# A change to a kernel

A Trainium2 kernel in raw Bass. Each change is traced through the code before it is run; then its result is given, and at the end why.

## The inputs

From the reference program:

~~~python
D_MODEL = 2048
BATCH = 1
SEQ = 512
DEPTH = 1
DEC_BATCH = 1
DEC_SEQ = 32
PAST_LEN = 512
CHUNK = 64
CONV_DIM = D_MODEL // 2
CONV_WIDTH = 31
GLA_HEADS = 4
GLA_DK = D_MODEL // 16
GLA_DV = D_MODEL // 8
GLA_RANK = 16
GLA_TAU = 16.0
QK_DIM = GLA_HEADS * GLA_DK
V_DIM = GLA_HEADS * GLA_DV
IN_COLS = 2 * CONV_DIM + 2 * QK_DIM + 2 * V_DIM + GLA_RANK
PEER_HEADS = 8
PEER_NKEYS = 128
PEER_TOPK = 16
PEER_DKEY = 256
PEER_BLOCK = 128
N_EXPERTS = PEER_NKEYS * PEER_NKEYS
LN_EPS = 1e-5
ALPHA = (2.0 * DEPTH) ** 0.25
BETA = (8.0 * DEPTH) ** -0.25
kernel_name = 'hymba_conformer_gla_peer_stream'
_drawn_inputs = setup_inputs
def setup_inputs(seed: int = 0) -> dict:
    key = jax.random.key(seed)
    ks = jax.random.split(key, 24)
    nrm = lambda i, shape, s: jax.random.normal(ks[i], shape, jnp.float32) * s
    dsc = D_MODEL ** -0.5
    w_in = jnp.concatenate([
        nrm(0, (DEPTH, D_MODEL, CONV_DIM), dsc * BETA),
        nrm(1, (DEPTH, D_MODEL, CONV_DIM), dsc),
        nrm(2, (DEPTH, D_MODEL, 2 * QK_DIM), dsc),
        nrm(3, (DEPTH, D_MODEL, V_DIM), dsc * BETA),
        nrm(4, (DEPTH, D_MODEL, V_DIM + GLA_RANK), dsc),
    ], axis=-1)
    return {
        'x_prompt': nrm(5, (BATCH, SEQ, D_MODEL), 1.0),
        'x_sample': nrm(6, (DEC_BATCH, DEC_SEQ, D_MODEL), 1.0),
        'state_conv': nrm(7, (DEPTH, DEC_BATCH, CONV_WIDTH - 1, CONV_DIM), 0.5),
        'state_gla': nrm(8, (DEPTH, DEC_BATCH, GLA_HEADS, GLA_DK, GLA_DV), 0.5),
        'w_in': w_in,
        'conv_w': nrm(9, (DEPTH, CONV_WIDTH, CONV_DIM), CONV_WIDTH ** -0.5),
        'conv_b': nrm(10, (DEPTH, CONV_DIM), 0.02),
        'conv_ln_g': 1.0 + nrm(11, (DEPTH, CONV_DIM), 0.02),
        'conv_ln_b': nrm(12, (DEPTH, CONV_DIM), 0.02),
        'gla_gate_w': nrm(13, (DEPTH, GLA_RANK, QK_DIM), GLA_RANK ** -0.5),
        'gla_gate_b': 1.0 + nrm(14, (DEPTH, QK_DIM), 0.1),
        'gla_norm_g': 1.0 + nrm(15, (DEPTH, V_DIM), 0.02),
        'w_out': nrm(16, (DEPTH, D_MODEL, D_MODEL), dsc * BETA),
        'ln1_g': 1.0 + nrm(17, (DEPTH, D_MODEL), 0.02),
        'ln1_b': nrm(18, (DEPTH, D_MODEL), 0.02),
        'peer_w_query': nrm(19, (DEPTH, D_MODEL, PEER_HEADS * PEER_DKEY), dsc),
        'peer_sub_keys': nrm(20, (DEPTH, PEER_HEADS, 2, PEER_NKEYS, PEER_DKEY // 2), (PEER_DKEY // 2) ** -0.5),
        'peer_u': nrm(21, (DEPTH, N_EXPERTS, D_MODEL), dsc),
        'peer_v': nrm(22, (DEPTH, N_EXPERTS, D_MODEL), BETA),
        'ln2_g': 1.0 + nrm(23, (DEPTH, D_MODEL), 0.02),
        'ln2_b': jax.random.normal(jax.random.fold_in(key, 99), (DEPTH, D_MODEL), jnp.float32) * 0.02,
    }
def setup_inputs(seed=0):
    import zlib
    import numpy as np
    out = dict(_drawn_inputs(seed))
    spreads = {}
    factors = {'conv_ln_g': 3.089,
     'conv_ln_b': 3.152,
     'gla_norm_g': 3.164,
     'ln2_g': 2.882,
     'ln2_b': 2.846}
    for name, (base, spread) in spreads.items():
        noise = np.random.default_rng([zlib.crc32(name.encode()), seed]).standard_normal(out[name].shape)
        drawn = base * np.exp(spread * noise) if base else spread * noise
        out[name] = __import__('jax').numpy.asarray(drawn.astype(out[name].dtype))
    for name, factor in factors.items():
        out[name] = (out[name] * factor).astype(out[name].dtype)
    return out
~~~

## The kernel

This version passes the check below. Parts that the changes do not touch are left out, as marked.

~~~python
from contextlib import ExitStack
import numpy as np
import concourse.bass as bass
from concourse import mybir
from concourse.alu_op_type import AluOpType as ALU
F32 = mybir.dt.float32
F32R = mybir.dt.float32r
BF16 = mybir.dt.bfloat16
U32 = mybir.dt.uint32
I32 = mybir.dt.int32
ACT = mybir.ActivationFunctionType
AX = mybir.AxisListType.X
P = 128
TP, TS = 512, 32
T = TP + TS
TH = T // 2
TQ = T // 4
D = 2048
KT = D // P
CONV, CW = 1024, 31
CT = CONV // P
# ... lines 22 to 24 left out
HEADS, DK, DV, RANK = 4, 128, 256, 16
TAU = 16.0
CH = 64
NC = TP // CH
PH, NKEY, TOPK = 8, 128, 16
# ... lines 30 to 65 left out
class Counts:
# ... lines 67 to 80 left out
    def lag(self, ins, sem):
        self.inc(ins, sem)
        v = self.value(sem)
        if not (isinstance(v, int) and v <= 1):
# ... lines 85 to 87 left out
class _Loop:
    def __init__(self, c, n, per):
        self.c, self.n, self.per = c, n, {s.name: k for s, k in per.items()}
    def __enter__(self):
        self.fori = self.c.eng.Fori(0, self.n)
        reg = self.fori.__enter__()
        self.before = dict(self.c.base)
        self.c.loops.append((reg, self.per))
        return reg
    def __exit__(self, *e):
        self.c.loops.pop()
        if e[0] is None:
# ... lines 100 to 104 left out
def program(nc, xT, w_in, w_f, w_out, w_q, u_t, v_t, conv_state, conv_w, conv_vec, gla_state,
            gate_w, gate_b, norm_g, ln_vec, sub_keys, ident_in, iota_in, masks_in,
            y_out, conv_p, conv_s, gla_p, gla_s, g_dram, h_dram, yf_dram, hf_dram):
    ctx = ExitStack()
    with ctx:
# ... lines 110 to 112 left out
        def sem(name):
            return ctx.enter_context(nc.semaphore(name))
        ROW = T * 4
# ... lines 116 to 118 left out
        TILE = KT * P * 4
# ... lines 120 to 127 left out
        wraw = at("wraw", [P, 2, KT, P], F32, R0)
        wh = at("wh", [P, 2, KT, P], F32R, R0 + 2 * TILE)
        wl = at("wl", [P, 2, KT, P], F32R, R0 + 4 * TILE)
# ... lines 131 to 178 left out
        skT = at("skT", [P, 2 * PH, P], F32, M0 + 2 * ROW)
# ... lines 180 to 205 left out
        r_f = at("r_f", [TS, SLOTS], F32, S0 + 17184)
        fold = at("fold", [P, TS], F32, S0 + 17696)
        zeros = at("zeros", [P, 4, TD], F32, S0)
        s_ids = at("s_ids", [P, SLOTS], U32, S0 + 17824)
        s_hid = at("s_hid", [P, SLOTS], U32, S0 + 18336)
        s_gate = at("s_gate", [P, SLOTS], F32, S0 + 18848)
        s_h = at("s_h", [P, SLOTS], F32, S0 + 19360)
        s_w = at("s_w", [P, SLOTS], F32, S0 + 19872)
        s_tok = at("s_tok", [P, 1], F32, S0 + 20384)
        hb = at("hb", [P, 2, 2, T], F32, M0)
        Wh = [at(f"Wh{v}", [P, EG, TD], F32R, X0 + v * 2 * EG * ROWD) for v in range(2)]
        Wl = [at(f"Wl{v}", [P, EG, TD], F32R, X0 + v * 2 * EG * ROWD + EG * ROWD) for v in range(2)]
        G0 = X0 + 4 * EG * ROWD
        gath = [at(f"gath{v}", [P, D], F32, G0 + v * D * 4) for v in range(3)]
        y_x = at("y_x", [P, D], F32, G0 + 3 * D * 4)
        HG = G0 + 4 * D * 4
        assert M0 + 4 * ROW <= HG and HG + EG * ROWD <= M0 + 4 * ROW + 2 * HK * TH * 4
        y_sp = at("y_sp", [P, D], F32, HG + EG * ROWD)
        assert HG + EG * ROWD + D * 4 <= M1
        acc = at("acc", [P, KT, T], F32, M1)
        gt = at("gt", [P, EG, TD], F32, S0)
        hg = at("hg", [P, EG, TD], F32, HG)
        wt = at("wt", [P, 2, TD], F32, S0 + EG * ROWD)
        assert (EG + 2) * ROWD <= 15520
        fsum1 = at("fsum1", [P, T], F32, M0)
        fsum2 = at("fsum2", [P, T], F32, M0 + ROW)
        fsq = [at(f"fsq{u}", [P, T], F32, M0 + (2 + u) * ROW) for u in range(2)]
        XT = HK * TH * 4
        t1h, t1l, t2h = [at(n, [P, HK, TH], F32R, M0 + 4 * ROW + j * XT) for j, n in enumerate(("t1h", "t1l", "t2h"))]
        t2l, t4h, t4l = [at(n, [P, HK, TH], F32R, M1 + j * XT) for j, n in enumerate(("t2l", "t4h", "t4l"))]
        xt_raw = at("xt_raw", [P, HK, TH], F32, M1 + 3 * XT)
        wraw2 = at("wraw2", [P, KT, P], F32, M1 + 3 * XT)
        assert 4 * ROW + 3 * XT == KT * ROW and 4 * XT == KT * ROW
        ps = ctx.enter_context(nc.psum_tensor("ps", [P, 8, 512], F32))
        x_in = [sem(f"x_in{i}") for i in range(4)]
        consts_in, wf_in, keys_in = sem("consts_in"), sem("wf_in"), sem("sub_keys_in")
        w_in_s = [sem("w_slot0_in"), sem("w_slot1_in")]
        whi, wlo = sem("w_hi_split"), sem("w_lo_split")
        mm = sem("tile_mm_done")
        x_hi, x_lo = sem("x_hi_split"), sem("x_lo_split")
        f_mm, f_out, z_out, ones_set = sem("f_mm"), sem("f_out"), sem("z_out"), sem("ones_set")
        dve, act = sem("dve_step"), sem("act_step")
        gz_mm, soft, gz_ra, gz_rd = sem("gate_mm"), sem("softplus"), sem("gate_read_act"), sem("gate_read_dve")
        vt_mm, vt_out, kt_mm, kt_out = sem("v_turned"), sem("v_out"), sem("k_turned"), sem("k_out")
        dist_s, decay_s, qke, sc_mm, sc_out = (
            sem("distances"), sem("decays"), sem("qk_decayed"), sem("score_mm"), sem("score_out"))
        qb_s, kd_s, p_mm, p_out, o_mm, o_out, rs_mm, head_out = (
            sem("q_from_start"), sem("k_to_end"), sem("kv_mm"), sem("states"), sem("o_mm"), sem("o_out"),
            sem("rms_mm"), sem("head_done"))
        gs_in, st_out = sem("gla_state_in"), sem("gla_state_out")
        cst_in, cst_out = sem("conv_state_in"), sem("conv_state_out")
        sg_s, glu_s, yf_s, csq_s, csq_u, yf_st, cst_s, cmean_mm, stat_s, ycn_s, ysilu_s, mixh_s, mix_s, mixc_s = (
            sem("gate_sigmoid"), sem("glu_done"), sem("conv_done"), sem("conv_square"),
            sem("conv_square_used"), sem("conv_stored"),
            sem("conv_sums"), sem("conv_mean_mm"), sem("conv_stats_moved"), sem("conv_normed"),
            sem("conv_silu"), sem("mix_hi"), sem("head_mix_ready"),
            sem("conv_mix_ready"))
        tap_s, hf_st, hf_in = sem("conv_tap"), sem("head_stored"), sem("heads_back")
        yf_in = [sem("conv_back0"), sem("conv_back1")]
        r_s, rsq_s, rsq_u, rst_s, rmean_mm, x2n_s, x2a_s, x2h_s, x2_s, sc_set = (
            sem("residual_ready"), sem("residual_square"), sem("residual_square_used"), sem("norm1_sums"),
            sem("norm1_mean_mm"), sem("x2_normed"), sem("x2_scaled"), sem("x2_hi"), sem("x2_ready"),
            sem("score_pad_set"))
        inv_s, root_s = sem("inverse_variance"), sem("inverse_deviation")
        q_out, s_mm, s_out, topk_s, gd_s, ge_s, picks_s = (
            sem("q_out"), sem("key_scores"), sem("key_scores_out"), sem("head_picked"), sem("gate_diff"),
            sem("gate_exp"), sem("picks_ready"))
        zero_set, g_zero, g_ids, g_put, pk_s = (
            sem("zeros_set"), sem("g_cleared"), sem("g_indices"), sem("g_scattered"), sem("rest_packed"))
        h_st = [sem("h_stored0"), sem("h_stored1")]
        g_in = [sem(f"g_pair{q}_in") for q in range(EG // 2)]
        h_in = [sem(f"h_pair{q}_in") for q in range(EG // 2)]
        h_out, w_s, y_add = sem("gelu_out"), sem("w_pair_ready"), sem("y_added")
# ... lines 279 to 309 left out
        NZ, NCV, NO, NQ = 6 * HEADS, 2 * CT, KT, 2 * PH
        A_OUT, A_Q, A_U = NZ + NCV, NZ + NCV + NO, NZ + NCV + NO + NQ
        BLK = 10
        assert BLK * HEADS == A_OUT and 2 * HEADS == CT
        A_V = A_U + KU
        D0 = A_V
        halves = [slice(h * TH, (h + 1) * TH) for h in range(2)]
        e_state, e_sample = NPAD + TP, NPAD + TP + NPAD
        LAST = HEADS - 1
        def n_conv(c):
            return A_OUT - 4 if c == CT - 1 else BLK * (c // 2) + 2 * (c % 2)
        def n_head(h, j):
            return BLK * h + 4 + j - (2 if h == LAST and j < 4 else 0)
# ... lines 323 to 336 left out
        def f(ap):
            return ap.bitcast(F32)
        def raw(t, half):
            w = (wraw[:, 1], wraw[:, 0], wraw2[:])[t % 3]
# ... lines 341 to 343 left out
        def x_part(a, c, h):
            return a[:, c * HK:(c + 1) * HK, halves[h]]
# ... lines 346 to 352 left out
        def hblk(i, r, h):
            return hb[:, i % 2, r, halves[h]]
        block = ctx.enter_context(nc.Block())
        @block.sync
        def _(sp):
            def load(dst, src, s):
                sp.dma_start(dst, src).then_inc(s, 16)
            def tile(src, u):
                load(wraw[:, u], src, w_in_s[u])
            def pairs(w):
                return w.rearrange("(n u) p k c -> n u p k c", u=2)
            load(x_raw[:, 0:4], xT[:, 0:4], x_in[0])
            load(wf_raw[:], w_f, wf_in)
            tile(pairs(w_in)[0, 0], 0)
            for i in range(1, 4):
                load(x_raw[:, 4 * i:4 * i + 4], xT[:, 4 * i:4 * i + 4], x_in[i])
            tile(pairs(w_in)[0, 1], 1)
            for dst, src in ((ident, ident_in), (iota, iota_in), (cvec, conv_vec), (gb, gate_b), (ng, norm_g),
                             (lvec, ln_vec), (masks, masks_in), (gw, gate_w), (cwt, conv_w)):
                load(dst[:], src, consts_in)
            def stream(src, n0, i0, i1):
                s = pairs(src)
                with sp.Fori(0, i1 - i0) as i:
                    for u in range(2):
                        sp.wait_ge(wlo, i * 2 + (n0 + u - 1))
                        tile(s[bass.ds(i + i0, 1), u].rearrange("o p k c -> (o p) k c"), u)
            i_last = BLK * LAST // 2
            stream(w_in, 2, 1, i_last + 1)
            for i, p in enumerate((i_last + 2, i_last + 3, i_last + 1, i_last + 4)):
                for u in range(2):
                    sp.wait_ge(wlo, 2 * (i_last + 1 + i) + u - 1)
                    tile(pairs(w_in)[p, u], u)
            stream(w_out, A_OUT, 0, NO // 2)
            s = pairs(w_q)
            for u in range(2):
                sp.wait_ge(wlo, A_Q + u - 1)
                tile(s[0, u], u)
            sp.wait_ge(mm, A_Q)
            load(skT[:], sub_keys, keys_in)
            for u in range(2):
                sp.wait_ge(wlo, A_Q + 2 + u - 1)
                tile(s[1, u], u)
            for k in range(KT):
                sp.wait_ge(x2a_s, k + 1)
                load(x2_dram[:, k], x2t[k % NX][:], x2_st[k % NX])
            stream(w_q, A_Q + 4, 2, NQ // 2)
            us = u_t.rearrange("(g n) p k c -> g n p k c", n=EG)
            v_src = v_t.rearrange("(g i) j (d e) c -> g i d j e c", i=EG, d=2)
            v_dst = v_rows.rearrange("(g e j) (i d c) -> g i d j e c", e=EG, j=P, i=EG, d=2)
            def v_rows_in(g, m):
                for d in range(2):
                    to = v_dst[g, m, d] if isinstance(g, int) else v_dst[bass.ds(g, 1), m, d].rearrange("o j e c -> (o j) e c")
                    fr = v_src[g, m, d] if isinstance(g, int) else v_src[bass.ds(g, 1), m, d].rearrange("o j e c -> (o j) e c")
                    load(to, fr, rows_in)
            with sp.Fori(0, KU // EG) as g:
                for m in range(EG):
                    sp.wait_ge(wlo, g * EG + (A_U + m - 1))
                    tile(us[bass.ds(g, 1), m].rearrange("o p k c -> (o p) k c"), m % 2)
                    v_rows_in(g, m)
            for t in range(2 * NP):
                if t < 2:
                    sp.wait_ge(wlo, A_U + KU - t)
                elif t == 2:
                    sp.wait_ge(xt_lo, 4)
                else:
                    kind = 4 if (t - 3) % 2 else 3
                    sp.wait_ge(op_lo, n_op(kind, (t - 3) // 2) + 1)
                g, m = (KU + t) // EG, (KU + t) % EG
                load((wraw[:, 1], wraw[:, 0], wraw2[:])[t % 3], us[g, m], pair_in[t % 3])
                v_rows_in(g, m)
            vs = v_t.rearrange("(g n) p k c -> g n p k c", n=EG)
            def g_pair(g, q):
                a = g_rows[g] if isinstance(g, int) else g_rows[bass.ds(g, 1)].rearrange("o j e t -> (o j) e t")
                load(gt[:, 2 * q:2 * q + 2], a[:, 2 * q:2 * q + 2], g_in[q])
            def h_pair(g, q):
                a = h_dense[g, q] if isinstance(g, int) else h_dense[bass.ds(g, 1), q].rearrange("o p u t -> (o p) u t")
                load(hg[:, 2 * q:2 * q + 2], a, h_in[q])
            def v_tile_in(g, m):
                sp.wait_ge(dlo, g * EG + (A_V + m - 1 - D0))
                tile(vs[g, m] if isinstance(g, int) else vs[bass.ds(g, 1), m].rearrange("o p k c -> (o p) k c"), m % 2)
# ... lines 433 to 444 left out
            def acc_load(j):
                load(acc[:, 4 * j:4 * j + 4], x2_dram[:, 4 * j:4 * j + 4], acc_in[j])
# ... lines 447 to 466 left out
                    g_pair(2, m - 6)
            def v_group_in(g, last=False):
                for m in range(EG):
                    v_tile_in(g, m)
                    if m < 2:
                        used(g, m + 2)
                        g_pair(g + 1, m + 2)
                    elif m < 6:
                        h_pair(g + 1, m - 2)
                    elif not last:
                        used(g + 1, m - 6)
                        g_pair(g + 2, m - 6)
            with sp.Fori(1, NG - 2) as g:
                v_group_in(g)
            v_group_in(NG - 2, True)
            for m in range(EG):
                v_tile_in(NG - 1, m)
            for k in range(0, KT, 2):
                sp.wait_ge(n2_out, k + 2)
                sp.dma_start(y_out[:, k:k + 2], acc[:, k:k + 2]).then_inc(y_st, 16)
            sp.wait_ge(y_st, 16 * (KT // 2))
        @block.gpsimd
        def _(pool):
            nc.gpsimd.memset(ones[:], 1.0).then_inc(ones_set, 1)
            def lo(n, u, freed):
                pool.wait_ge(whi, n + 1)
                if freed is not None:
                    pool.wait_ge(mm, freed)
                for k in range(0, KT, 4):
                    part = slice(k, k + 4)
                    ins = nc.gpsimd.tensor_tensor(wl[:, u, part], wraw[:, u, part], f(wh[:, u, part]), ALU.subtract)
                ins.then_inc(wlo, 1)
            for u in range(2):
                lo(u, u, None)
            def lo_pairs(i0, i1):
                with pool.Fori(i0, i1) as i:
                    for u in range(2):
                        lo(i * 2 + u, u, i * 2 + (u - 1))
            lo_pairs(1, A_OUT // 2 + 1)
            for c in range(CT):
                pool.wait_ge(mixh_s, c + 5)
                nc.gpsimd.tensor_tensor(ml[:, c], yf[:, c], f(mh[:, c]), ALU.subtract).then_inc(mixc_s, 1)
            lo_pairs(A_OUT // 2 + 1, A_Q // 2)
            lo(A_Q, 0, A_Q - 1)
            pool.wait_ge(rst_s, 1)
            lo(A_Q + 1, 1, A_Q)
            for k in range(KT):
                pool.wait_ge(x2h_s, k + 1)
                nc.gpsimd.tensor_tensor(xl[:, k], x2t[k % NX][:], f(xh[:, k]), ALU.subtract).then_inc(x2_s, 1)
            lo_pairs(A_Q // 2 + 1, D0 // 2)
            def column(a, x, s):
                return a[:, s:s + 1] if s < SLOTS else x[:, s - SLOTS:s - SLOTS + 1]
            def v_gather(s):
                if s >= 3:
                    pool.wait_ge(slot_s, s - 2)
                nc.gpsimd.indirect_dma_start(
                    gath[s % 3][:], None, v_rows,
                    bass.IndirectOffsetOnAxis(ap=column(s_ids, x_ids, s), axis=0)).then_inc(sv_in[s % 3], 16)
            def h_gather(s):
                nc.gpsimd.indirect_dma_start(
                    column(s_h, x_h, s), None, h_elem,
                    bass.IndirectOffsetOnAxis(ap=column(s_hid, x_hid, s), axis=0)).then_inc(sh_in[s // HB], 16)
            pool.wait_ge(g_ids, 1)
            r_gate = picks[0:TS, 0, REST].rearrange("p h k -> p (h k)")
            for b in range(NB):
                to, fr = slice(b * TS, (b + 1) * TS), slice(b * XSLOTS, (b + 1) * XSLOTS)
                for dst, src in ((x_ids, r_ids), (x_hid, r_hid), (x_gate, r_gate)):
                    nc.gpsimd.dma_start(dst[to], src[:, fr]).then_inc(pk_s, 16)
            pool.wait_ge(g_zero, 16 * 2 * NG)
            pool.wait_ge(pk_s, 16 * 3 * NB)
            def put(idx, gate):
                nc.gpsimd.indirect_dma_start(
                    g_elem, bass.IndirectOffsetOnAxis(ap=idx, axis=0), gate, None,
                    compute_op=ALU.add).then_inc(g_put, 16)
            for h in range(PH):
                if h:
                    pool.wait_ge(g_put, 16 * PUTS * h)
                for k in range(TOPK):
                    c = h * TOPK + k
                    for tt in G_TILES:
                        put(g_idx[:, tt, c:c + 1], picks[:, 0, tt, h, k:k + 1])
            pool.wait_ge(ids_s, 1)
            pool.wait_ge(rows_in, 16 * 2 * NKEY)
            pool.wait_ge(prod, NOPS)
            for v in range(2):
                pool.wait_ge(h_st[v], 32 * (NKEY // 4))
            for s in range(HB):
                h_gather(s)
            for s in range(ALL):
                v_gather(s)
                if s + HB < ALL:
                    h_gather(s + HB)
            pool.wait_ge(root_s, HEADS + 4)
            for i, k in enumerate(POOL_K):
                nc.gpsimd.tensor_tensor(acc[:, k], acc[:, k], fsum1[:], ALU.subtract).then_inc(n2_pool, 1)
                pool.wait_ge(n2_pool, 2 * i + 1)
                nc.gpsimd.tensor_tensor(acc[:, k], acc[:, k], fsum2[:], ALU.mult).then_inc(n2_pool, 1)
        @block.tensor
        def _(pe):
            mat = nc.tensor.matmul
            def job(u, n, ah, al, out, waits, first_k=None, ks=range(KT), begin=True, end=True, split=None):
                if begin:
                    s, v = split or (wlo, n + 1)
                    pe.wait_ge(s, v)
                    for s, v in waits:
                        pe.wait_ge(s, v)
                for k in ks:
                    if first_k:
                        first_k(k)
                    for w, m in ((wh, ah), (wh, al), (wl, ah)):
                        for h in range(2):
                            ins = mat(out[:, h], w[:, u, k], m[:, k, halves[h]],
                                      start=(begin and k == ks[0] and w is wh and m is ah),
                                      stop=(end and k == ks[-1] and w is wl))
                if end:
                    ins.then_inc(mm, 1)
            pe.wait_ge(wf_in, 16)
            for k in range(KT):
                if k % 4 == 0:
                    pe.wait_ge(x_in[k // 4], 16)
                for h in range(2):
                    ins = mat(ps[0:RANK, 4 + h, 0:TH], wf_raw[:, k], x_raw[:, k, halves[h]],
                              start=(k == 0), stop=(k == KT - 1))
            ins.then_inc(f_mm, 1)
            def mean_mm(s1, s2, b, wait, value, done):
                pe.wait_ge(wait, value)
                for j, s in enumerate((s1, s2)):
                    for i in range(2):
                        ins = mat(ps[:, b + 2 * j + i, 0:TH], ones[:], s[:, halves[i]], start=True, stop=True)
                ins.then_inc(done, 1)
            def quarter_sums(s, bank, j, first=True, last=True):
                for q in range(4):
                    ins = mat(ps[32 * q:32 * q + 32, bank, j * TQ:(j + 1) * TQ], ones[:, 0:32], s[:, quarter(q)],
                              start=first, stop=last)
                return ins
            def norm_mm(s1, s2, bank, wait, value, done):
                pe.wait_ge(wait, value)
                quarter_sums(s1, bank, 0)
                quarter_sums(s2, bank, 1).then_inc(done, 1)
                for i in range(2):
                    ins = mat(yr(0)[:, i], ones[:], s1[:, halves[i]], start=True, stop=True)
                ins.then_inc(done, 1)
            def spread(dev, n, to):
                pe.wait_ge(root_s, n)
                for q in range(4):
                    ins = mat(to[:, q // 2, q % 2 * TQ:(q % 2 + 1) * TQ],
                              ident[:, 32 * q:32 * q + 1].to_broadcast([P, P]), dev, start=True, stop=True)
                ins.then_inc(q_spread, 1)
            def conv_waits(c, gate):
                if c == CT - 1:
                    return [(z_out, 6 * LAST + 3 + gate)]
# ... lines 618 to 620 left out
            def conv_piece(h, i):
                c, gate, q = 2 * h + 2 + i // 8, i // 4 % 2, i % 4
                if h == LAST:
                    if i < 8:
                        head_job(h, 4 + i // 4, ks=range(4 * q, 4 * q + 4), begin=(q == 0), end=(q == 3))
                    return
                if c == CT - 1:
                    head_job(LAST, gate, ks=range(4 * q, 4 * q + 4), begin=(q == 0), end=(q == 3))
                    return
                job(gate, n_conv(c) + gate, xh, xl, zr(gate), conv_waits(c, gate),
                    ks=range(4 * q, 4 * q + 4), begin=(q == 0), end=(q == 3))
            def head_job(h, j, **part):
                if h == LAST and j not in (2, 3):
# ... lines 634 to 636 left out
                job(j % 2, n_head(h, j), xh, xl, zr(j % 2), w, **part)
            def vg_pieces(h, i):
                j, q = 2 + i // 2, i % 2
                if h == LAST and j >= 4:
                    c, gate = CT - 1, j - 4
                    job(gate, n_conv(c) + gate, xh, xl, zr(gate), conv_waits(c, gate),
                        ks=range(8 * q, 8 * q + 8), begin=(q == 0), end=(q == 1))
                    return
                head_job(h, j, ks=range(8 * q, 8 * q + 8), begin=(q == 0), end=(q == 1))
            def gates(h):
                pe.wait_ge(f_out, 1)
                pe.wait_ge(consts_in, 16 * 9)
                if h:
                    pe.wait_ge(inv_s, h)
                for i in range(2):
                    ins = mat(ps[:, 4 + i, 0:TH], gw[:, h], flr[:, halves[i]], start=True, stop=True)
                ins.then_inc(gz_mm, 1)
            def gla(h):
                if h < LAST:
# ... lines 656 to 658 left out
                for l in range(7):
# ... lines 660 to 668 left out
                    for c, t0, n in chunks:
# ... lines 670 to 672 left out
                        ins = mat(ps[0:n, bank, col:col + n], a[:, t0:t0 + n], m[:, t0:t0 + n],
# ... lines 674 to 698 left out
                for c in range(NC):
                    ins = mat(ps[:, 4 + c // 2, (c % 2) * DV:(c % 2 + 1) * DV], kdN[:, c], vN[:, c],
# ... lines 701 to 704 left out
                mat(ps[:, 4, 0:DV], kdN[0:TS, NC], vN[0:TS, NC], start=True, stop=True).then_inc(p_mm, 1)
# ... lines 706 to 710 left out
                def o_scores(v):
                    for c, t0, n in chunks:
                        mat(o_ps(v, c, t0, n), vN[0:n, c, v * P:(v + 1) * P], scT[0:n, c, 0:n],
                            start=(c == 0 or (c == NC and v == 0)), stop=False)
                def o_states(v):
                    for c, t0, n in chunks[1:]:
                        ins = mat(o_ps(v, c, t0, n), state[:, c % NC, v * P:(v + 1) * P], qe[1][:, t0:t0 + n],
# ... lines 718 to 728 left out
                if h == LAST:
# ... lines 730 to 737 left out
                for i in range(2):
                    for v in range(2):
                        ins = mat(ps[:, 4 + i, 0:TH], ones[:], ke[v][:, halves[i]], start=(v == 0), stop=(v == 1))
                ins.then_inc(rs_mm, 1)
                for i in range(8, 16):
                    if h + 1 == LAST and i == 12:
                        gates(LAST)
# ... lines 745 to 747 left out
            for c in range(2):
                for gate in range(2):
                    job(gate, n_conv(c) + gate, xh, xl, zr(gate), conv_waits(c, gate))
            for h in range(HEADS):
                if h < LAST:
# ... lines 753 to 757 left out
                else:
                    pe.wait_ge(mixc_s, k + 1)
            pe.wait_ge(z_out, NZ)
            for k in range(CT, KT, 2):
                for u in range(2):
                    job(u, A_OUT + u, mh, ml, zr(u), [(stat_s, 1)], w_out_k, ks=range(k, k + 2),
                        begin=(k == CT), end=False)
            for k in range(CT - 4):
                for u in range(2):
                    job(u, A_OUT + u, mh, ml, zr(u), [], w_out_k, ks=range(k, k + 1), begin=False, end=False)
            for u in range(2):
                job(u, A_OUT + u, mh, ml, zr(u), [], w_out_k, ks=range(CT - 4, CT), begin=False)
            with pe.Fori(1, NO // 2) as i:
                for u in range(2):
                    job(u, i * 2 + (A_OUT + u), mh, ml, zr(u), [(r_s, i * 2 + (u - 1))])
            norm_mm(sum1, sum2, QB, rst_s, 1, rmean_mm)
            spread(tmp[1][:, 0:TQ], HEADS + 2, yr(1))
            def x2_k(k):
                pe.wait_ge(x2_s, k + 1)
            def q_job(u, n):
                job(u, n + A_Q, xh, xl, zr(u), [(q_out, n - 1)])
            def key_scores(u, n):
                pe.wait_ge(q_out, n + 1)
                if not (isinstance(n, int) and n < 2):
                    pe.wait_ge(s_out, n - 1)
                for tt, (t0, m) in enumerate(TOPK_TILES):
                    o_ps = ps[0:m, 4 + 2 * u, tt * P:tt * P + P] if tt < 4 else ps[0:m, 5 + 2 * u, 0:P]
                    key = skT[:, n] if isinstance(n, int) else skT[:, bass.ds(n, 1)].rearrange("p o c -> p (o c)")
                    ins = mat(o_ps, qT[:, u, t0:t0 + m], key, start=True, stop=True)
                ins.then_inc(s_mm, 1)
            for k in range(KT - 6):
                for u in range(2):
                    job(u, A_Q + u, xh, xl, zr(u), [(r_s, NO)], x2_k, ks=range(k, k + 1), begin=(k == 0), end=False)
            for u in range(2):
                job(u, A_Q + u, xh, xl, zr(u), [], x2_k, ks=range(KT - 6, KT), begin=False)
            pe.wait_ge(keys_in, 16)
            key_scores(0, 0)
            with pe.Fori(1, NQ // 2) as i:
                q_job(0, i * 2)
                key_scores(1, i * 2 - 1)
                q_job(1, i * 2 + 1)
                key_scores(0, i * 2)
            key_scores(1, NQ - 1)
            pe.wait_ge(q_out, NQ)
            with pe.Fori(0, KU // 4) as i:
                for w in range(4):
                    n = i * 4 + w
                    job(w % 2, n + A_U, xh, xl, zr(w % 2), [(h_out, n + 1)])
            def product(kind, ready, waits, bh, bl, q):
                pe.wait_ge(op_lo, ready)
                for s, v in waits:
                    pe.wait_ge(s, v)
                ah, al = op_part(wh, q), op_part(wl, q)
                for k in range(HK):
                    for w, m in ((ah, bh), (ah, bl), (al, bh)):
                        ins = mat(bank(kind), w[:, k], m[:, k], start=(k == 0 and w is ah and m is bh),
                                  stop=(k == HK - 1 and w is al))
                ins.then_inc(prod, 1)
            def pair(i, first=False):
                n = [n_op(kind, 0) + 1 if first else i * 7 + j for j, kind in enumerate((1, 2, 4, 5, 6, 3, 7))]
                product(1, n[0], [] if first else [(blk_sum, i * 7 - 6)],
                        x_part(xh, 0, 0), x_part(xl, 0, 0), op_slot(1, 0))
                product(2, n[1], [(h_out, KU + 1)] if first else [(blk_sum, i * 7 - 5)],
                        x_part(xh, 1, 0), x_part(xl, 1, 0), op_slot(2, 0))
                if not first:
                    product(4, n[2], [(blk_sum, i * 7 - 3)], t4h[:], t4l[:], op_slot(4, 0))
                product(5, n[3], [(h_out, KU + 2), (xt_lo, 1)] if first else [(blk_sum, i * 7 - 1)],
                        t1h[:], t1l[:], op_slot(5, 0))
                product(6, n[4], [(part_s, i + 1)] + ([(xt_lo, 2)] if first else []),
                        t2h[:], t2l[:], op_slot(6, 0))
                product(3, n[5], [] if first else [(blk_sum, i * 7)],
                        x_part(xh, 1, 1), x_part(xl, 1, 1), op_slot(3, 0))
                product(7, n[6], [(xt_lo, 4)] if first else [],
# ... lines 831 to 833 left out
            with pe.Fori(1, NP) as i:
                pair(i)
            product(4, NOPS, [(blk_sum, 7 * NP - 3)], t4h[:], t4l[:], op_slot(4, NP - 1))
            def v_products(v, u, d, e, out, begin, end):
                for w, m in ((wh, Wh[v]), (wh, Wl[v]), (wl, Wh[v])):
                    ins = mat(out, w[:, u, d * EG + e], m[:, e],
                              start=(begin and e == 0 and w is wh and m is Wh[v]),
                              stop=(end and e == EG - 1 and w is wl))
                return ins
            def v_out(i, u, d):
                k = 2 * u + d if isinstance(i, int) and i == 0 else None
                return (ps[:, KEEP[k], 0:TD], True) if k in KEEP else (yd(u, d), False)
            def v_tile(g, v, i, u):
                pe.wait_ge(dlo, (g * EG + (A_V + u + 1 - D0)) + i * 2)
                pe.wait_ge(w_s, g * (EG // 2) + EG // 2)
                for d in range(2):
                    pe.wait_ge(y_add, g * KT + (i * 4 + (2 * u + d + 1)))
                    out, kept = v_out(i, u, d)
                    for e in range(EG):
                        ins = v_products(v, u, d, e, out, not kept or (isinstance(g, int) and g == 0),
                                         not kept or (isinstance(g, int) and g == NG - 1))
                    ins.then_inc(mm, 1)
            def v_tiles(g, v, i0):
                with pe.Fori(i0, EG // 2) as i:
# ... lines 858 to 874 left out
            v_group(1, 1)
            with pe.Fori(1, NG // 2 - 1) as g:
                for v in range(2):
                    v_group(g * 2 + v, v)
            pe.wait_ge(blk_sum, 7 * NP)
            for m in range(EG):
                v_tile(NG - 2, 0, m // 2, m % 2)
                if m < 4:
                    if m == 0:
                        pe.wait_ge(y_sp_s, 1)
                    else:
                        pe.wait_ge(y_sp_u, m)
                    for j in range(4):
                        k = 4 * m + j
                        ins = nc.tensor.transpose(ps[:, TURN, j * P:(j + 1) * P], y_sp[:, k * P:(k + 1) * P], ident[:])
                    ins.then_inc(y_turn, 1)
                if m == EG - 2:
                    pe.wait_ge(y_sp_u, 4)
                    pe.wait_ge(y_sp_s, 2)
                    for k in range(KT):
                        ins = mat(ps[:, TURN, k * TS:(k + 1) * TS], y_x[:, k * P:(k + 1) * P], fold[:],
                                  start=True, stop=True)
                    ins.then_inc(y_turn, 1)
            v_group(NG - 1, 1)
            norm_mm(fsum1, fsum2, QB, n2_st, 1, n2_mm)
            spread(fsq[1][:, 0:TQ], HEADS + 3, yr(1))
            spread(fsq[1][:, 0:TQ], HEADS + 3, zr(0))
        @block.scalar
        def _(a):
            C = Counts(a)
            go = nc.scalar.activation
            def hi(n, u, freed):
                a.wait_ge(w_in_s[u], n * 8 + (16 - 8 * u))
                if freed is not None:
                    a.wait_ge(mm, freed)
                go(wh[:, u], wraw[:, u], ACT.Copy).then_inc(whi, 1)
            a.sem_inc(h_out, 2)
            for i in range(4):
                a.wait_ge(x_in[i], 16)
                go(xh[:, 4 * i:4 * i + 4], x_raw[:, 4 * i:4 * i + 4], ACT.Copy).then_inc(x_hi, 1)
            hi(0, 0, None)
            hi(1, 1, None)
            a.wait_ge(f_mm, 1)
            go(parts(flr[:]), ps[0:RANK, 4:6, 0:TH], ACT.Copy).then_inc(f_out, 1)
            a.wait_ge(consts_in, 16 * 9)
            def root(buf, n):
                a.wait_ge(inv_s, n + 1)
                go(buf[:], buf[:], ACT.Sqrt).then_inc(root_s, 1)
            def root_quarters(buf, n):
                a.wait_ge(inv_s, n + 1)
                go(buf, buf, ACT.Sqrt).then_inc(root_s, 1)
            def gla_state_in(h):
                a.dma_start(state[:, 0], gla_state[:, h]).then_inc(gs_in, 16)
            gla_state_in(0)
            a.wait_ge(x_lo, 4)
            a.dma_start(cst[:], conv_state).then_inc(cst_in, 16)
            def conv_value(c):
                n = n_conv(c)
                a.wait_ge(mm, n + 1)
                hi(n + 2, 0, None)
            def conv_gate(c):
                n, e = n_conv(c) + 1, c % 2
                a.wait_ge(mm, n + 1)
                if c >= 2:
                    a.wait_ge(yf_s, c - 1)
                go(ext[:, e, NPAD:NPAD + TH], ps[:, 2, 0:TH], ACT.Sigmoid)
                go(ext[:, e, NPAD + TH:e_state], ps[:, 3, 0:TP - TH], ACT.Sigmoid)
                go(ext[:, e, e_sample:EXT], ps[:, 3, TP - TH:TH], ACT.Sigmoid).then_inc(sg_s, 1)
                hi(n + 2, 1, None)
            def conv_square(c):
# ... lines 945 to 952 left out
            def evict(h, j, rounds=True):
# ... lines 954 to 959 left out
                go(parts(z[:, j]), zr(j % 2), ACT.Silu if j >= 4 else ACT.Copy,
                   scale=DK ** -0.5 if j == 0 else 1.0).then_inc(z_out, 1)
                if rounds:
                    hi(n + 2, j % 2, n + 1)
            def decay(h, l):
                a.wait_ge(dist_s, 7 * h + l + 1)
                n = TP if l == 0 else T
                go(dist[l % 2][:, 0:n], dist[l % 2][:, 0:n], ACT.Exp, scale=1.0 / TAU).then_inc(decay_s, 1)
            def gla(h):
# ... lines 969 to 975 left out
                C.done(go(qe[0][:], qe[0][:], ACT.Exp, scale=-1.0), act)
# ... lines 977 to 989 left out
                go(qe[0][:], bcum[:], ACT.Exp, scale=1.0 / TAU).then_inc(decay_s, 1)
# ... lines 991 to 995 left out
                go(dist[0][:], dist[0][:], ACT.Exp, scale=1.0 / TAU).then_inc(decay_s, 1)
# ... lines 997 to 1001 left out
                go(vN[:, 0:NC].rearrange("p (b c) v -> p b (c v)", c=2), ps[0:CH, 4:8, :], ACT.Copy).then_inc(vt_out, 1)
                a.wait_ge(vt_mm, 2 * h + 2)
                go(vN[0:TS, NC], ps[0:TS, 4, 0:DV], ACT.Copy).then_inc(vt_out, 1)
                a.wait_ge(kt_mm, h + 1)
                go(kdN[:, 0:NC].rearrange("p (b c) v -> p b (c v)", c=4), ps[0:CH, 4:6, :], ACT.Copy)
                go(kdN[0:TS, NC], ps[0:TS, 6, 0:P], ACT.Copy).then_inc(kt_out, 1)
# ... lines 1008 to 1021 left out
                for v in range(2):
                    go(z[:, 2 + v, 0:TP], ps[:, 4 + v, :], ACT.Copy)
                    go(ke[v][:, 0:TP], ps[:, 4 + v, :], ACT.Square)
                go(z[:, 2:4, TP:T], ps[:, 6, 0:2 * TS].rearrange("p (v t) -> p v t", v=2), ACT.Copy)
# ... lines 1026 to 1052 left out
            for i in range(0, CT, 2):
                if i == CT - 2:
                    a.wait_ge(head_out, HEADS)
                go(mh[:, CT + i:CT + i + 2], hf[:, i:i + 2], ACT.Copy).then_inc(mixh_s, 1)
            for c in range(CT + 1):
                if c < CT:
                    a.wait_ge(ycn_s, c + 1)
                    go(yf[:, c], yf[:, c], ACT.Silu, scale=cvec[:, 1, c:c + 1],
                       bias=cvec[:, 2, c:c + 1]).then_inc(ysilu_s, 1)
                if c:
                    a.wait_ge(ysilu_s, c)
                    go(mh[:, c - 1], yf[:, c - 1], ACT.Copy).then_inc(mixh_s, 1)
            def mix_tile(i, t0, u):
                a.wait_ge(mm, i * 2 + (t0 + u + A_OUT + 1))
                hi(i * 2 + (t0 + u + A_OUT + 2), u, None)
# ... lines 1068 to 1083 left out
            def x2_scale(k):
                a.wait_ge(x2n_s, k + 1)
                go(x2t[k % NX][:], x2t[k % NX][:], ACT.Identity, scale=lvec[:, 0, k:k + 1],
                   bias=lvec[:, 1, k:k + 1]).then_inc(x2a_s, 1)
            def x2_round(k):
                a.wait_ge(x2a_s, k + 1)
                go(xh[:, k], x2t[k % NX][:], ACT.Copy).then_inc(x2h_s, 1)
# ... lines 1091 to 1098 left out
            def q_evict(u, n, hi_next):
                a.wait_ge(mm, n + (A_Q + 1))
                if not (isinstance(n, int) and n < 2):
                    a.wait_ge(s_mm, n - 1)
                go(parts(qT[:, u]), zr(u), ACT.Copy).then_inc(q_out, 1)
                if hi_next:
                    hi(n + (A_Q + 2), u, None)
            def score_evict(n, slot, first=False):
# ... lines 1107 to 1109 left out
                go(sc[:, slot, 0:4].rearrange("p q k -> p (q k)"), ps[:, 4 + 2 * (slot % 2), :], ACT.Copy)
                go(sc[0:TS, slot, 4], ps[0:TS, 5 + 2 * (slot % 2), 0:P], ACT.Copy).then_inc(s_out, 1)
# ... lines 1112 to 1115 left out
            with a.Fori(1, NQ // SC - 1) as i:
# ... lines 1117 to 1132 left out
            def x_sum_hi(to, n):
                a.wait_ge(xt_s, n)
                go(to, xt_raw[:], ACT.Copy).then_inc(xt_hi, 1)
            def op_round(kind, i):
                freed, q = op_freed(kind, i), op_slot(kind, i)
                if freed is None:
# ... lines 1139 to 1146 left out
                go(op_part(wh, q), op_src(kind, i), ACT.Copy).then_inc(op_hi, 1)
# ... lines 1148 to 1175 left out
            for i in range(NP):
# ... lines 1177 to 1179 left out
                go(hblk(i, 0, 0), bank(1), ACT.Copy).then_inc(part_s, 1)
# ... lines 1181 to 1192 left out
            for e in range(EG):
                a.wait_ge(wp0_s, e + 1)
                go(Wh[0][:, e], wt[:, e % 2], ACT.Copy).then_inc(wh0_s, 1)
# ... lines 1196 to 1199 left out
            def w_round(g, v, q):
                a.wait_ge(wp_s, g * (EG // 2) + (EG // 2 + q + 1))
                go(Wh[v][:, 2 * q:2 * q + 2], wt[:], ACT.Copy).then_inc(wh_s, 1)
# ... lines 1203 to 1207 left out
            with a.Fori(0, (NG - 2) // 2) as i:
# ... lines 1209 to 1221 left out
            go(parts(fsum1[:]), yr(0), ACT.Copy, scale=1.0 / D)
            root_quarters(fsq[1][:, 0:TQ], HEADS + 2)
            a.wait_ge(q_spread, 5)
            go(parts(fsum2[:]), zr(0), ACT.Copy).then_inc(root_s, 1)
            for k in range(KT):
# ... lines 1227 to 1230 left out
                go(acc[:, k], acc[:, k], ACT.Identity, scale=lvec[:, 2, k:k + 1],
# ... lines 1232 to 1239 left out
        def _(v_):
# ... lines 1241 to 1245 left out
            v_.sem_inc(y_add, AHEAD)
            C.base[y_add.name] = AHEAD
            v_.sem_inc(rsq_u, 1)
# ... lines 1249 to 1259 left out
            v_.wait_ge(consts_in, 16 * 9)
# ... lines 1261 to 1264 left out
            def gla(h):
                q, k, c1 = z[:, 0], z[:, 1], 2 * h + (h < LAST)
                if h == LAST:
# ... lines 1268 to 1271 left out
                if h < LAST:
# ... lines 1273 to 1313 left out
                end = bcum[:, 0:TP].rearrange("p (c t) -> p c t", c=NC)
                tt_(dist[0][:, 0:TP].rearrange("p (c t) -> p c t", c=NC),
                    end[:, :, CH - 1:CH].to_broadcast([P, NC, CH]), end, ALU.subtract)
# ... lines 1317 to 1329 left out
                if h == LAST:
                    glu(CT - 1)
                conv_end(c1)
                if h == LAST:
# ... lines 1334 to 1347 left out
                if h == HEADS - 1:
# ... lines 1349 to 1351 left out
                    v_.sem_inc(cst_s, 1)
# ... lines 1353 to 1355 left out
                if h == LAST:
# ... lines 1357 to 1429 left out
            for h in range(HEADS):
                if h < LAST:
# ... lines 1432 to 1458 left out
            with C.loop(NO // 2, {dve: 4, r_s: 2, rsq_u: 2}) as i:
                for u in range(2):
                    n = bass.ds(i * 2 + u, 1)
                    v_.wait_ge(mm, i * 2 + (A_OUT + u + 1))
# ... lines 1463 to 1467 left out
            v_.sem_inc(rst_s, 1)
# ... lines 1469 to 1471 left out
            for ks in [(0,)] + [(k, k + 1) for k in range(1, KT - 1, 2)] + [(KT - 1,)]:
                for k in ks:
# ... lines 1474 to 1477 left out
                for k in ks:
                    v_.wait_ge(dve, C.value(dve) - (k != ks[-1]))
# ... lines 1480 to 1580 left out
            def op_low(kind, i, n):
                v_.wait_ge(op_hi, n + 1)
                q = op_slot(kind, i)
                C.inc(tt_(op_part(wl, q), op_src(kind, i), f(op_part(wh, q)), ALU.subtract), op_lo)
# ... lines 1585 to 1632 left out
            def v_lo_first(n):
                v_.wait_ge(whi, A_V + n + 1)
                C.inc(tt_(wl[:, n], wraw[:, n], f(wh[:, n]), ALU.subtract), dlo)
# ... lines 1636 to 1645 left out
            def add_pair(n):
# ... lines 1647 to 1659 left out
                v_.sem_inc(y_add, 1)
                C.base[y_add.name] += 1
            def add_y(n, d):
                if n < (NG - 1) * EG and 2 * (n % EG) + d in KEEP:
                    v_.sem_inc(y_add, 1)
# ... lines 1665 to 1676 left out
            def v_lo_split(n):
                v_.wait_ge(whi, A_V + n + 1)
                v_.wait_ge(mm, A_V + 2 * n - 2)
                C.inc(tt_(wl[:, n % 2], wraw[:, n % 2], f(wh[:, n % 2]), ALU.subtract), dlo)
# ... lines 1681 to 1711 left out
            for s in (wp_s, wh_s, w_s):
                v_.sem_inc(s, EG // 2)
# ... lines 1714 to 1722 left out
            for n in range((NG - 1) * EG):
                g, m = n // EG, n % EG
                if n == (NG - 2) * EG:
                    v_.wait_ge(slot_s, SLOTS)
                    v_.sem_inc(y_sp_s, 1)
# ... lines 1728 to 1732 left out
                if n == (NG - 2) * EG + EG - 2:
                    v_.wait_ge(slot_s, ALL)
                    v_.sem_inc(y_sp_s, 1)
# ... lines 1736 to 1760 left out
            v_.sem_inc(n2_st, 1)
# ... lines 1762 to 1777 left out
def kernel(x_prompt, x_sample, state_conv, state_gla, w_in, conv_w, conv_b, conv_ln_g, conv_ln_b,
# ... lines 1779 to 1795 left out
    ins = {
# ... lines 1797 to 1811 left out
        "sub_keys": np.ascontiguousarray(
# ... lines 1813 to 1835 left out
~~~

## The check

Each version is built for the chip and then run in the instruction-level simulator with its race detector on. The run must end, and the outputs must be finite and agree with the reference within bounds. A version can fail by a data race, a semaphore race, a deadlock, NaN or inf, wrong values, a read of memory that it has not written, or a refusal by the build. The simulator fills memory that was never written with NaN and refuses most reads of bytes that still belong to an earlier tile.

## Change 1, to the kernel above

~~~diff
--- before.py
+++ after.py
@@ -238,9 +238,9 @@
         assert 4 * ROW + 3 * XT == KT * ROW and 4 * XT == KT * ROW
         ps = ctx.enter_context(nc.psum_tensor("ps", [P, 8, 512], F32))
         x_in = [sem(f"x_in{i}") for i in range(4)]
-        consts_in, wf_in, keys_in = sem("consts_in"), sem("wf_in"), sem("sub_keys_in")
+        consts_in, wf_in = sem("consts_in"), sem("wf_and_sub_keys_in")
         w_in_s = [sem("w_slot0_in"), sem("w_slot1_in")]
-        whi, wlo = sem("w_hi_split"), sem("w_lo_split")
+        whi, wlo, w_add = sem("w_hi_split"), sem("w_lo_split"), sem("w_low_added")
         mm = sem("tile_mm_done")
         x_hi, x_lo = sem("x_hi_split"), sem("x_lo_split")
         f_mm, f_out, z_out, ones_set = sem("f_mm"), sem("f_out"), sem("z_out"), sem("ones_set")
@@ -388,7 +388,7 @@
                 sp.wait_ge(wlo, A_Q + u - 1)
                 tile(s[0, u], u)
             sp.wait_ge(mm, A_Q)
-            load(skT[:], sub_keys, keys_in)
+            load(skT[:], sub_keys, wf_in)
             for u in range(2):
                 sp.wait_ge(wlo, A_Q + 2 + u - 1)
                 tile(s[1, u], u)
@@ -498,11 +498,20 @@
                 ins.then_inc(wlo, 1)
             for u in range(2):
                 lo(u, u, None)
+            def lo_added(i, u):
+                n = i * 2 + u
+                pool.wait_ge(whi, n + 1)
+                nc.gpsimd.dma_start(f(wl[:, u]), wraw[:, u], accum_op=ALU.add).then_inc(w_add, 16)
+                pool.wait_ge(w_add, i * 32 + (16 * u - 16))
+                pool.sem_inc(wlo, 1)
+            with pool.Fori(1, BLK * LAST // 2 + 1) as i:
+                for u in range(2):
+                    lo_added(i, u)
             def lo_pairs(i0, i1):
                 with pool.Fori(i0, i1) as i:
                     for u in range(2):
                         lo(i * 2 + u, u, i * 2 + (u - 1))
-            lo_pairs(1, A_OUT // 2 + 1)
+            lo_pairs(BLK * LAST // 2 + 1, A_OUT // 2 + 1)
             for c in range(CT):
                 pool.wait_ge(mixh_s, c + 5)
                 nc.gpsimd.tensor_tensor(ml[:, c], yf[:, c], f(mh[:, c]), ALU.subtract).then_inc(mixc_s, 1)
@@ -790,7 +799,7 @@
                     job(u, A_Q + u, xh, xl, zr(u), [(r_s, NO)], x2_k, ks=range(k, k + 1), begin=(k == 0), end=False)
             for u in range(2):
                 job(u, A_Q + u, xh, xl, zr(u), [], x2_k, ks=range(KT - 6, KT), begin=False)
-            pe.wait_ge(keys_in, 16)
+            pe.wait_ge(wf_in, 32)
             key_scores(0, 0)
             with pe.Fori(1, NQ // 2) as i:
                 q_job(0, i * 2)
@@ -907,6 +916,8 @@
                 a.wait_ge(w_in_s[u], n * 8 + (16 - 8 * u))
                 if freed is not None:
                     a.wait_ge(mm, freed)
+                if isinstance(n, int) and 2 <= n < BLK * LAST + 2:
+                    go(wl[:, u], wraw[:, u], ACT.Copy, scale=-1.0)
                 go(wh[:, u], wraw[:, u], ACT.Copy).then_inc(whi, 1)
             a.sem_inc(h_out, 2)
             for i in range(4):
~~~

### Trace

1. The hunks in order.
 - Semaphores: `keys_in` goes, `wf_in` becomes a shared name, and `w_add` is new.
 - sync: the `skT` load now increments `wf_in`.
 - gpsimd: `lo_added` handles i = 1 to 15 with an accumulating DMA from `wraw[:, u]` into `wl[:, u]`, using `w_add` and `wlo`. `lo_pairs` now starts at 16.
 - tensor: `pe.wait_ge(wf_in, 32)` replaces the `keys_in` wait.
 - scalar: `hi` adds a scaled Copy into `wl[:, u]` for 2 <= n < 32.

2. Shared `wf_in`. The first load brings it to 16, and PE waits for 16 at its start. Can the second load's increments meet that early wait? The second load is issued after `sp.wait_ge(mm, A_Q)`. The counter `mm` grows only from jobs that follow `pe.wait_ge(wf_in, 16)` in PE's program. So the first value is complete and consumed before the second DMA starts. At 32 both DMAs have fully landed, and `skT` is ready for `key_scores(0, 0)`. No printed line uses `keys_in` any more. One semaphore is removed and one added, so the count is unchanged.

3. Does the arithmetic still give the low part? Copying with scale -1.0 into `wl` might suggest -wraw, and then adding `wraw` would give zero. But `wl` is `F32R`, as `wh` is, so the write rounds: `wl` = -round(wraw) = -wh, with magnitudes rounded alike. The DMA adds full `wraw`, which gives wraw - wh. The old line computed `wraw - f(wh)`, so the value is the same. The DMA writes through `f(...)` as F32, so the difference gets no further rounding on that write. It is already small relative to `wh`, so any rounding difference is second order and far below what a bound would see.

4. Is the range the same on both sides? With LAST = 3 and BLK = 10, `BLK * LAST + 2` = 32, so ACT prepares n = 2..31. Pool's loop runs i = 1..15, hence n = 2..31. `isinstance(n, int)` would skip the copy for a register n. `n_conv` and `n_head` use integer tests such as `c == CT - 1` and `h == LAST`, and `conv_gate` branches on `c >= 2`. Running them: c = 0, 1 give 0..3; head 0 gives 4..9; c = 2, 3 give 10..13; head 1 gives 14..19; c = 4, 5 give 20..23; head 2 gives 24..29; c = 6 gives 30, 31; head 3 begins at 32. Each eviction calls `hi(n + 2, ...)`, so tiles 2..31 come from n = 0..29. Some calls made with `rounds=False` are left out. On these numbers the two ranges agree.

5. `w_add` by hand. i=1,u=0: wait 32+0-16 = 16 after the first DMA. i=1,u=1: 32 after the second. A middle trip, i=8,u=0: wait 240; DMAs so far are 2*7+1 = 15, giving 240. Last, i=15,u=1: wait 480; 30 DMAs give 480. Every DMA is fully waited for before the next is issued, so two DMAs never share a partial count.

6. Overwriting `wl`. May ACT write slot u while the matmuls of tile n-2 still read it? `conv_value` waits `mm >= n+1` in terms of the old n, then calls `hi(n + 2, ...)`; `evict` passes `n + 1` as `freed`. For new tile 2 this is mm >= 1, for tile 17 mm >= 16, and for tile 31 mm >= 30. Each job waited on `wlo` first, so the earlier low-part write is also past. The same guard already has to protect `wh[:, u]`, which ACT overwrites at the same place; the new write asks for nothing more.

7. Does `whi` cover the new ACT write? The negative copy has no increment; the following `wh` Copy has `then_inc(whi, 1)`. The Trainium skill describes ScalarE's queue as strict FIFO, and the increment sits on an engine instruction that follows the copy, not on a trailing nop. The passing sequences of `go(ext...)` with a single final increment also depend on this completion order. The DMA waits for `whi >= n+1`, and Pool then waits for the complete DMA.

8. Does `wraw` survive long enough? SP reloads its slot after `wlo` reaches n-1 for new tile n. Tile 4 waits `1*2 + (2+0-1)` = 3, so tile 2's `sem_inc` has happened, after that DMA's full 16. ACT's two reads came before `whi`. Tile 32 waits 2*16-1 = 31, hence tile 30 is finished. Closed at both ends.

9. `wlo` mixes engine increments and sequencer increments. At the seam, can tile 2's `pool.sem_inc(wlo, 1)` replace `lo(1, 1, None)`'s increment at PE's `wlo >= 2`? It follows DMA completion; that DMA needs whi >= 3, hence mm >= 1. This chain includes `lo(0)`, but not explicitly `lo(1)`. The DMA is a Pool-issued software DMA, though, queued behind `lo(1)`'s tensor_tensor on the Q7 cores. The Trainium skill gives GpSimd a strict FIFO per Q7, not a barrier across the eight cores, so this is a thin spot. In time, job 0's 96 matmul pairs and a whole DMA lie in between. A detector keeping Pool's order sees the increments in order. At the other seam, tile 31's increment precedes `lo(32)` in Pool's program, so the order holds.

10. Legality of the DMA. It is SBUF to SBUF, issued from GpSimd, which is where the skill places accumulation. Both sides are F32 after `f`, so there is no cast. Each row has 16*128 = 2048 contiguous elements, equal to the skill's CCE maximum for trn2. The destination names each element once. The skill warns that another access beside an accumulate loses data; ACT's write precedes it via `whi`, and PE follows via `wlo`. Whether the builder objects to an F32 writer ahead of an F32R matmul, the Trainium skill does not say.

11. Progress: Pool now waits on ACT and the DMA, and neither waits for tile n's own `wlo`. SP waits for the preceding same-slot tile, already reachable. No cycle appears.

12. Forecast: the riskiest new access is the accumulating DMA on `wl[:, u]`. The `whi` wait closes it on one side and `pool.wait_ge(w_add, i * 32 + (16 * u - 16))` before `sem_inc` on the other. The residual risks are the `wlo` seam at tile 1 and an unseen builder rule on F32R producers. A pass is expected.

Verdict before the run: it passes the check (chance of passing: 70 in 100).

### Result

The version failed with a semaphore race.

~~~text
SemaphoreRace: Pool (I-1230) increments semaphore 109:w_lo_split from 2 to 3 and is not ordered after SP (I-21505)'s wait for it >= 2, which can be met by Pool (I-1213) (incremented it to 2) and also by this update: on hardware the wait may pass after either.
~~~

## Trying a fix

Step 9 found this seam. Pool I-1213 is the completion increment of `lo(1, 1, None)`, to 2; I-1230 is tile 2's `pool.sem_inc(wlo, 1)`, to 3. SP I-21505 waits for 2 before loading tile 3. Pool needs `wlo >= 2` before its first sequencer increment.

~~~diff
--- before.py
+++ after.py
@@ -505,4 +505,5 @@
                 pool.wait_ge(w_add, i * 32 + (16 * u - 16))
                 pool.sem_inc(wlo, 1)
+            pool.wait_ge(wlo, 2)
             with pool.Fori(1, BLK * LAST // 2 + 1) as i:
                 for u in range(2):
~~~

The new wait passes only after both `lo` calls have completed, so tile 2's increment is ordered after the two increments that SP counted. Later `sem_inc` calls follow one another on Pool, and `lo(32)` starts after the last of them. No deadlock arises, since `lo(0)` and `lo(1)` need only the first two `whi` increments. The wait adds no count. What remains is a fault hidden so far, chiefly in the accumulating DMA or its F32 view of `wl`. Chance of passing: 83 in 100.

The patched version passed the check.

The run confirms that `pool.wait_ge(wlo, 2)` removes the race and that the check met no second fault behind it; the patched version was not run on a chip. The patch cures the fault and keeps the accumulating DMAs. It gives up any overlap of `lo(1, 1, None)` with tile 2's DMA. The same wait just before the `pool.sem_inc(wlo, 1)` of the first trip would also order the increments, but no run tested it.

## Why change 1 failed

The rule behind the message: an increment that a wait for at least a count did not count, but that could help meet it in place of a counted one, is safe only when it is ordered after the wait or after the increments that the wait counted. Before the change, tile 2's increment sat on a later Pool engine instruction, whose completion follows that of `lo(1, 1, None)`; its `mm` >= 1 alone did not prove this.

On a chip, the Trainium skill's PSUM page says a sequencer-only increment follows dispatch, not completion. An early pass would let SP overwrite `wraw[:, 1]` while it is read. Job 0 and a DMA lie between, so actual harm is unclear (not run).

The trace in hindsight. Step 9 reached the place and closed it wrongly. It called the missing link to `lo(1)` "a thin spot", then wrote "A detector keeping Pool's order sees the increments in order." That assumed issue order puts a sequencer increment behind an engine completion, which the PSUM page's rule on trailing nops denies. The elapsed time it cited is not an order.

It tested only PE's wait for 2. Step 8 recounted SP's waits of 3 and 31 and wrote "Closed at both ends", skipping the first trip's u=1, where `i * 2 + (n0 + u - 1)` gives 2.

Step 9 also miscounts: 16 k × 3 products × 2 halves is 96 matmuls, not 96 pairs. Step 6 fails at the same seam: it wrote "Each job waited on `wlo` first, so the earlier low-part write is also past", but job 1's wait for 2 could likewise be met by `lo(0)` plus tile 2's `sem_inc`. It did not prove that `lo(1, 1, None)` had finished before ACT writes tile 3's `wl[:, 1]`. The added wait in the patched version closes that as well. Step 12 listed the seam as a residual risk but still forecast a pass.

To carry over. When a completion `then_inc` on a counting semaphore gives way to a sequencer `sem_inc` partway through the count, check at the seam that a wait or an explicit drain covers the earlier engine instruction's completion before the `sem_inc`, or that the `sem_inc` is ordered after every wait that the earlier count alone should meet. Test every engine's wait on the values around that seam, the loader's first trips included.
